# A change to a kernel

A Trainium2 kernel in raw Bass. Each change is traced through the code before it is run; then its result is given, and at the end why.

## The inputs

From the reference program:

~~~python
D_MODEL = 1024
BATCH = 1
SEQ = 512
DEPTH = 1
GRID_W = 64
NA_HEADS = 8
NA_HEAD_DIM = 64
NA_WIDTH = NA_HEADS * NA_HEAD_DIM
WIN_H_MAX = 8
WIN_W = 16
GLA_HEADS = 4
GLA_DK = 64
GLA_DV = 128
GLA_KEY_WIDTH = GLA_HEADS * GLA_DK
GLA_VAL_WIDTH = GLA_HEADS * GLA_DV
GLA_GATE_RANK = 16
GLA_GATE_NORMALIZER = 16.0
GLA_CHUNK = 64
MIX_WIDTH = NA_WIDTH + GLA_VAL_WIDTH
IN_SIZES = (NA_WIDTH, NA_WIDTH, NA_WIDTH, GLA_KEY_WIDTH, GLA_KEY_WIDTH, GLA_VAL_WIDTH, GLA_VAL_WIDTH, GLA_GATE_RANK, GLA_GATE_RANK)
IN_PROJ_WIDTH = sum(IN_SIZES)
N_GROUPS = 4
EXPERTS_PER_GROUP = 8
N_EXPERTS = N_GROUPS * EXPERTS_PER_GROUP
TOP_K_IN_GROUP = 2
D_FF_EXPERT = 512
RMS_EPS = 1e-6
kernel_name = 'hybrid_na_gla_hiermoe_encoder'
_drawn_inputs = setup_inputs
def setup_inputs(seed: int = 0) -> dict:
    key = jax.random.key(seed)
    ks = jax.random.split(key, 20)
    nrm = lambda k, shape, scale: jax.random.normal(k, shape, jnp.float32) * scale
    L = DEPTH
    return {
        'x': nrm(ks[0], (BATCH, SEQ, D_MODEL), 1.0),
        'norm_mix_g': 1.0 + nrm(ks[1], (L, D_MODEL), 0.01),
        'w_in': nrm(ks[2], (L, D_MODEL, IN_PROJ_WIDTH), D_MODEL ** -0.5),
        'w_g2_f': nrm(ks[3], (L, GLA_GATE_RANK, GLA_KEY_WIDTH), GLA_GATE_RANK ** -0.5),
        'b_g_f': nrm(ks[4], (L, GLA_KEY_WIDTH), 0.1),
        'w_g2_b': nrm(ks[5], (L, GLA_GATE_RANK, GLA_KEY_WIDTH), GLA_GATE_RANK ** -0.5),
        'b_g_b': nrm(ks[6], (L, GLA_KEY_WIDTH), 0.1),
        'gla_norm_g': 1.0 + nrm(ks[7], (L, GLA_DV), 0.01),
        'rpb': nrm(ks[8], (L, NA_HEADS, 2 * WIN_H_MAX - 1, 2 * WIN_W - 1), 0.02),
        'w_out': nrm(ks[9], (L, MIX_WIDTH, D_MODEL), MIX_WIDTH ** -0.5),
        'norm_ffn_g': 1.0 + nrm(ks[10], (L, D_MODEL), 0.01),
        'w_grp': nrm(ks[11], (L, D_MODEL, N_GROUPS), D_MODEL ** -0.5),
        'b_grp': nrm(ks[12], (L, N_GROUPS), 0.01),
        'w_exp': nrm(ks[13], (L, D_MODEL, N_EXPERTS), D_MODEL ** -0.5),
        'b_exp': nrm(ks[14], (L, N_EXPERTS), 0.01),
        'w_gate': nrm(ks[15], (L, N_EXPERTS, D_MODEL, D_FF_EXPERT), D_MODEL ** -0.5),
        'w_up': nrm(ks[16], (L, N_EXPERTS, D_MODEL, D_FF_EXPERT), D_MODEL ** -0.5),
        'w_down': nrm(ks[17], (L, N_EXPERTS, D_FF_EXPERT, D_MODEL), D_FF_EXPERT ** -0.5),
        'final_norm_g': 1.0 + nrm(ks[18], (D_MODEL,), 0.01),
    }
def setup_inputs(seed=0):
    import zlib
    import numpy as np
    out = dict(_drawn_inputs(seed))
    spreads = {}
    factors = {'norm_mix_g': 2.865,
     'b_g_f': 2.755,
     'gla_norm_g': 6.659,
     'rpb': 8.0,
     'norm_ffn_g': 3.817,
     'b_grp': 5.223,
     'b_exp': 5.499,
     'final_norm_g': 5.814}
    for name, (base, spread) in spreads.items():
        noise = np.random.default_rng([zlib.crc32(name.encode()), seed]).standard_normal(out[name].shape)
        drawn = base * np.exp(spread * noise) if base else spread * noise
        out[name] = __import__('jax').numpy.asarray(drawn.astype(out[name].dtype))
    for name, factor in factors.items():
        out[name] = (out[name] * factor).astype(out[name].dtype)
    return out
~~~

## The kernel

This version passes the check below. Parts that the changes do not touch are left out, as marked.

~~~python
from contextlib import ExitStack
import concourse.bass as bass
from concourse import mybir
ALU = mybir.AluOpType
ACT = mybir.ActivationFunctionType
AX = mybir.AxisListType
F32 = mybir.dt.float32
BF16 = mybir.dt.bfloat16
U32 = mybir.dt.uint32
I32 = mybir.dt.int32
P = 128
D = 1024
T = 512
TT = T // P
KC = D // P
GRID_W = 64
ROWS = T // GRID_W
# ... lines 18 to 29 left out
GLA_HEADS, DK, DV = 4, 64, 128
CHUNK = 64
NCH = T // CHUNK
HP = GLA_HEADS // 2
RANK = 16
# ... lines 35 to 38 left out
SLOTS = 64
# ... lines 40 to 43 left out
PIECES = 4
HALVED = range(25, LAST)
EPS = 1e-6
# ... lines 47 to 55 left out
IN_NQ, IN_NK, IN_NV, IN_GQK, IN_GV, IN_GR, IN_LR = 0, 512, 1024, 1536, 2048, 2560, 3072
def unit_bank(n):
    return 2 + n - GV_UNITS[0] if n in GV_UNITS else n % UNIT_BANKS
def landed(e, pieces_of_3):
    return sum(32 if n in HALVED else pieces_of_3 if n == 3 else 16 for n in range(e % SETS, e + 1, SETS))
def ff_chunk(k):
# ... lines 62 to 68 stand in the diff
        pbank = [ctx.enter_context(nc.psum_tensor(f"bank{i}", [P, 512], F32)) for i in range(8)]
        upper_b = ctx.enter_context(nc.sbuf_tensor("upper_b", [P, P], BF16))
        ones_b = ctx.enter_context(nc.sbuf_tensor("ones_b", [P, P], BF16))
        both_b = ctx.enter_context(nc.sbuf_tensor("both_b", [P, TT, EXPERTS], BF16))
        y_tok = nc.dram_tensor("y_tok", [2 * T * 2, D // 2], F32).ap()
        def sem(name):
            return ctx.enter_context(nc.semaphore(name))
        def at(kib, *shape):
            n = 1
            for s in shape:
                n *= s
            v = arena[:, words(kib):words(kib) + n]
            if len(shape) == 2:
                return v.rearrange("p (a b) -> p a b", b=shape[1])
            if len(shape) == 3:
                return v.rearrange("p (a b c) -> p a b c", b=shape[1], c=shape[2])
            return v
        hT = at(0, KC, T)
        w_buf = [at(16, KC, 512), at(32, KC, 512)]
        bias = at(48, NA_HEADS, 3, NKEY)
        na_v = at(72, 2 * BLOCKS - 1, 512)
        gz = at(78, 4, T)
        r_exp = at(78, TT, 512)
        gd = at(86, 4, T)
# ... lines 93 to 99 stand in the diff
        rpb_run = at(118, NA_HEADS, RPB_RUN)
        k_rel = at(118, 4, T)
        o_junk = at(126, 16, DV)
        hT_cols = at(110, KC, T)
        k_dec = at(126, 4, T)
        o_rows = at(126, TT, 512)
        w_og = [at(102, KC // 4, D), at(179, KC // 4, D)]
        w_on = at(112, KC // 2, D)
        q_exp = at(134, 4, T)
        scan_keep = at(140, T)
# ... lines 110 to 112 left out
        lr = at(142, T)
        probsT = [at(142, 4, P), at(195, 4, P)]
        x1 = at(144, TT, D)
        gla_gb = at(163, DV)
        s_prev = at(163, 4, NCH, DV)
# ... lines 118 to 124 stand in the diff
        gq = at(195, HP, T)
        gk = at(199, HP, T)
        st = at(195, 16, P)
        mask = at(203, 3, NKEY)
        w_lr = at(206, KC, 2 * RANK)
        gfb = at(128, D)
        wr_sb = at(203, KC, LG)
        small = at(160, 768)
        pos = [0]
        def take(n):
            v = small[:, pos[0]:pos[0] + n]
            pos[0] += n
            return v
        ident, upper, causal, iota, iota1 = take(128), take(128), take(64), take(SLOTS), take(SLOTS)
# ... lines 139 to 145 stand in the diff
        ssq2 = take(2 * TT).rearrange("p (t h) -> p t h", h=2)
        root2, rstd2 = take(TT), take(TT)
        ssq3, root3, rstd3 = take(TT), take(TT), take(TT)
        comb = take(2 * TT).rearrange("p (t k) -> p t k", k=2)
        most = take(1).bitcast(I32)
# ... lines 151 to 190 left out
        def down_unit(e):
            return at(unit_kib[(3 * e + 2) % UNITS], FC, D)
        got = [at(96, TT, D), at(112, TT, D)]
        res = at(16, TT, D)
        x2 = x1
        junk3 = at(0, TT, D)
# ... lines 197 to 213 left out
        g_hT = [at(64 + 4 * t, KC, P) for t in range(TT)]
        g_sil = at(132, FF)
        g_hid = at(134, FF)
# ... lines 217 to 230 stand in the diff
        e12_done, q_rel_done, k_rel_done, d3_done = sem("e12_done"), sem("q_rel_done"), sem("k_rel_done"), sem("d3_done")
        e3_done, dec_done, e4_done = sem("e3_done"), sem("dec_done"), sem("e4_done")
        k_dec_done, q_exp_done = sem("k_dec_done"), sem("q_exp_done")
# ... lines 234 to 269 left out
        x_d = x.rearrange("b (t p) d -> (b t) p d", p=P)
        out_d = out.rearrange("b (t p) d -> (b t) p d", p=P)
        win_d = w_in.rearrange("l (k p) n -> (l p) k n", p=P)
        wout_d = w_out.rearrange("l (k p) n -> (l p) k n", p=P)
        wg_d = w_gate.rearrange("e p (k f) -> e p k f", k=KC)
        wu_d = w_up.rearrange("e p (k f) -> e p k f", k=KC)
        wd_d = w_down.rearrange("l e (h p c) d -> (l e) p h (c d)", h=2, c=2)
        y_tok_d = y_tok.rearrange("(k t p h) d -> k t p (h d)", k=2, t=TT, h=2)
        def x1_by_chunk(t):
            return x1[:, t].rearrange("p (k q) -> p k q", k=KC)
        halves = [slice(0, KC // 2), slice(KC // 2, KC)]
        all_k = slice(0, KC)
        block = ctx.enter_context(nc.Block())
        groups = [("lr", None, IN_LR), ("gqk", 0, IN_GQK), ("gv", 1, IN_GV), ("gr", 0, IN_GR),
# ... lines 284 to 299 stand in the diff
            sp.dma_start(mask.rearrange("p a b -> p (a b)"), c_mask).then_inc(bias_in, 16)
            sp.dma_start(scan_keep, c_scan).then_inc(late_in, 16)
            sp.dma_start(gla_gb, gla_g.broadcast_to((P, DV))).then_inc(late_in, 16)
            sp.dma_start(b_r_sb, b_r.broadcast_to((P, LG))).then_inc(late_in, 16)
            sp.dma_start(tok_c, c_tok).then_inc(late_in, 16)
# ... lines 305 to 310 stand in the diff
            sp.wait_ge(bias_done, 3 * NA_HEADS)
            sp.dma_start(w_og[1], wout_d[:, 3 * KC // 4:]).then_inc(wog_in, 16)
            sp.dma_start(wr_sb, w_r).then_inc(g2_in, 16)
            sp.dma_start(gffn, g_ffn_T).then_inc(g2_in, 16)
# ... lines 315 to 322 left out
            sp.wait_ge(unit_done, 25)
# ... lines 324 to 344 left out
            for e in range(4, LAST):
# ... lines 346 to 349 left out
                if e in HALVED:
                    for ks, landed_in in ((halves[0], wg_in), (halves[1], wu_in)):
                        sp.dma_start(gate_unit(e)[:, ks], wg_d[e][:, ks]).then_inc(landed_in[e % SETS], 16)
                        sp.dma_start(up_unit(e)[:, ks], wu_d[e][:, ks]).then_inc(landed_in[e % SETS], 16)
# ... lines 354 to 358 left out
            for part in range(PIECES):
                ks = slice(part * KC // PIECES, (part + 1) * KC // PIECES)
                sp.dma_start(gate_unit(LAST)[:, ks], wg_d[LAST][:, ks]).then_inc(last_gu_in[part], 16)
                sp.dma_start(up_unit(LAST)[:, ks], wu_d[LAST][:, ks]).then_inc(last_gu_in[part], 16)
# ... lines 363 to 366 left out
            sp.dma_start(gfb, g_fin.broadcast_to((P, D))).then_inc(gf_in, 16)
# ... lines 368 to 373 left out
            general = sp.value_load(most[0:1, 0:1], min_val=0, max_val=T)
# ... lines 375 to 387 left out
            sp.wait_ge(out_stored, 16 * TT)
            sp.wait_ge(sooner_in, 16 * TT)
            for t in range(TT):
# ... lines 391 to 403 stand in the diff
                if n in GV_UNITS:
                    pe.wait_ge(z_done, n - GV_UNITS[0] + 1)
                elif n in GR_FIRST:
                    pe.wait_ge(unit_evicted, n - len(GV_UNITS) - UNIT_BANKS + 1)
                elif n >= UNIT_BANKS:
                    pe.wait_ge(unit_evicted, n - UNIT_BANKS + 1)
                for k in range(KC):
# ... lines 411 to 441 stand in the diff
                    tokens_stationary(g, t)
            pe.wait_ge(k_dec_done, 1)
            for m in range(4):
                if m >= 2:
                    pe.wait_ge(k_rows_done, m - 1)
                for t in range(TT):
                    mm = pe.transpose(pbank[6 + m % 2][:, t * P:(t + 1) * P], k_dec[:, m, t * P:(t + 1) * P], ident)
# ... lines 449 to 451 left out
            def scores(d):
                for j in range(NCH // 2):
                    for hp in range(HP):
                        for n in (2 * j, 2 * j + 1):
                            for par in range(2):
                                rows = slice(64 * par, 64 * par + 64)
                                c = (hp * (NCH // 2) + j) * CHUNK
                                mm = pe.matmul(pbank[2 + 2 * d + par][64 * (n % 2):64 * (n % 2) + 64, c:c + CHUNK],
                                               k_rel[rows, 2 * d + hp, n * CHUNK:(n + 1) * CHUNK],
                                               q_rel[rows, 2 * d + hp, n * CHUNK:(n + 1) * CHUNK], start=True, stop=True)
# ... lines 462 to 464 left out
            pe.wait_ge(win_in[4], 16)
            for s2 in range(4):
                weights_stationary(4, s2)
# ... lines 468 to 471 left out
                for s in (2 * s2, 2 * s2 + 1):
                    if s == NCH - 1:
                        continue
                    for hp in range(HP):
                        for d in range(2):
                            n = s if d == 0 else NCH - 1 - s
                            rows = slice(64 * (n % 2), 64 * (n % 2) + 64)
                            for par in range(2):
                                h = 2 * hp + par
                                mm = pe.matmul(
                                    pbank[6 + n % 2][64 * par:64 * par + 64, d * 256 + hp * DV:d * 256 + (hp + 1) * DV],
                                    k_rows[rows, 2 * d + hp, n // 2, par * DK:(par + 1) * DK],
                                    gv[rows, n // 2, h * DV:(h + 1) * DV], start=True, stop=True)
                    mm.then_inc(state_done, 1)
            pe.wait_ge(win_in[5], 16)
            for m in range(4):
                weights_stationary(5, m)
# ... lines 489 to 493 left out
            def o_cols(t, hp):
                return slice((t % 2) * 256 + hp * DV, (t % 2) * 256 + (hp + 1) * DV)
            for tp in range(TT // 2):
                for t in (2 * tp, 2 * tp + 1):
                    for hp in range(HP):
# ... lines 499 to 502 left out
                for t in (2 * tp, 2 * tp + 1):
                    for hp in range(HP):
                        for d in range(2):
                            for c in range(2):
# ... lines 507 to 509 left out
                                last = t == 2 * tp + 1 and hp == HP - 1 and (d == 1 or n == NCH - 1)
                                for par in range(2):
                                    rows = slice(64 * par, 64 * par + 64)
                                    mm = pe.matmul(o_bank(t, par)[64 * c:64 * c + 64, o_cols(t, hp)],
                                                   q_exp[rows, 2 * d + hp, n * CHUNK:(n + 1) * CHUNK],
                                                   s_prev[rows, 2 * d + hp, n], start=False, stop=last)
                mm.then_inc(o_done, 2)
            NU = PAIRS * BLOCKS
            def na_scores(i):
# ... lines 519 to 521 left out
                for par in range(2):
                    rows = slice(64 * par, 64 * par + 64)
                    k0 = KEY_START[b] * ROWS
                    mm = pe.matmul(pbank[2 + 2 * (i % 2) + par][:, 0:NKEY], na_q[rows, pair, b * P:(b + 1) * P],
                                   na_k[rows, pair, k0:k0 + NKEY], start=True, stop=True)
                mm.then_inc(s_done, 1)
            pe.wait_ge(win_in[6], 16)
# ... lines 529 to 532 left out
            pe.wait_ge(unit_evicted, 21)
            na_scores(0)
            na_scores(1)
            for h in range(GLA_HEADS):
                if h >= 2:
                    pe.wait_ge(yg_evicted, h - 1)
                for t in range(TT):
                    mm = pe.transpose(pbank[6 + h % 2][:, t * P:(t + 1) * P], o_rows[:, t, h * DV:(h + 1) * DV], ident)
# ... lines 541 to 545 left out
            pe.wait_ge(unit_evicted, 25)
# ... lines 547 to 665 left out
            def gate_up(e):
# ... lines 667 to 671 left out
                for k in range(KC):
# ... lines 673 to 676 left out
                    for half in range(2):
                        cols = slice(half * 256, (half + 1) * 256)
# ... lines 679 to 687 left out
            def hidden_T(e):
                pe.wait_ge(hid_done, e + 1)
                pe.nop(nofuse=True)
                for cc in range(2):
                    mm = pe.transpose(pbank[4][:, cc * P:(cc + 1) * P], hid[e % RING][:, cc:256:2], ident)
# ... lines 693 to 742 left out
            general = pe.value_load(most[0:1, 0:1], min_val=0, max_val=T)
            with pe.If(general > limit):
# ... lines 745 to 755 left out
                with pe.Fori(0, EXPERTS) as e:
                    pe.wait_ge(a_w, 48 * e + 48)
                    for t in range(TT):
# ... lines 759 to 766 left out
                        for k in range(FC):
                            mm = pe.transpose(pbank[3][:, k * P:(k + 1) * P], g_hid[:, ff_chunk(k)], ident)
# ... lines 769 to 774 left out
                        mm.then_inc(a_d, 1)
                        pe.wait_ge(a_acc, 2 * c + 3)
        @block.scalar
# ... lines 778 to 808 stand in the diff
            nc.scalar.activation(gE, gd, ACT.Exp, scale=-1.0).then_inc(expa_done, 1)
            act.wait_ge(expa_done, 1)
            nc.scalar.activation(gd, gE, ACT.Ln, bias=1.0).then_inc(softp_done, 1)
            gv_evict(5, 0)
            act.wait_ge(d1_done, 2)
            nc.scalar.activation(gE, gd, ACT.Exp, scale=1.0 / 16).then_inc(e12_done, 1)
            nc.scalar.activation(gz, gd, ACT.Exp, scale=-1.0 / 16).then_inc(e12_done, 1)
# ... lines 816 to 818 left out
            nc.scalar.activation(gE, gd, ACT.Exp, scale=1.0 / 16).then_inc(e3_done, 1)
            gbn = gb.rearrange("p m (n i) -> p m n i", i=CHUNK)
            nc.scalar.activation(dec[:, 0:2], gbn[:, 0:2, :, CHUNK - 1], ACT.Exp, scale=1.0 / 16).then_inc(dec_done, 1)
            nc.scalar.activation(dec[:, 2:4], gbn[:, 2:4, :, 0], ACT.Exp, scale=1.0 / 16).then_inc(dec_done, 1)
            act.wait_ge(k_rel_done, 1)
            nc.scalar.activation(gz, gb, ACT.Exp, scale=1.0 / 16).then_inc(e4_done, 1)
# ... lines 825 to 827 left out
            for t in range(TT):
                act.wait_ge(unit_done, 10 + t)
                nc.scalar.copy(rg[:, t], pbank[(9 + t) % 2][:])
                nc.scalar.activation(r_exp[:, t], pbank[(9 + t) % 2][:], ACT.Exp, scale=-1.0).then_inc(unit_evicted, 1)
            act.wait_ge(dec_done, 2)
            act.wait_ge(e4_done, 1)
            for m in range(4):
                act.wait_ge(kT_done, m + 1)
                nc.scalar.copy(k_rows[:, m].rearrange("p t j -> p (t j)"), pbank[6 + m % 2][:]).then_inc(k_rows_done, 1)
            act.wait_ge(scores_done, 2)
            act.wait_ge(st_zero, 1)
            for par in range(2):
                for c in range(2):
                    nc.scalar.copy(st[64 * c:64 * c + 64, par * 8:par * 8 + 8, 64 * c:64 * c + 64],
                                   pbank[4 + par][64 * c:64 * c + 64, :].rearrange("p (a i) -> p a i", i=CHUNK)
                                   ).then_inc(sb_copied, 1)
            for m in range(4):
                act.wait_ge(unit_done, 14 + m)
                nc.scalar.activation(na_q[:, m].rearrange("p (w r) -> p w r", r=ROWS),
                                     pbank[(13 + m) % 2][:].rearrange("p (r w) -> p w r", w=GRID_W),
                                     ACT.Identity, scale=NA_DIM ** -0.5).then_inc(unit_evicted, 1)
            act.wait_ge(k_dec_done, 1)
            for m in range(4):
                act.wait_ge(unit_done, 18 + m)
                nc.scalar.copy(na_k[:, m].rearrange("p (w r) -> p w r", r=ROWS),
                               pbank[(17 + m) % 2][:].rearrange("p (r w) -> p w r", w=GRID_W)).then_inc(unit_evicted, 1)
# ... lines 854 to 857 left out
            for t in range(TT):
                act.wait_ge(o_done, t // 2 * 2 + 2)
                for h in range(GLA_HEADS):
                    nc.scalar.activation(o_junk[:, 4 * t + h], o_slice(t, h), ACT.Square,
                                         accum_out=oss[:, t, h:h + 1]).then_inc(oss_done, 1)
            act.wait_ge(oms_done, 1)
            nc.scalar.activation(oroot, oss, ACT.Sqrt).then_inc(oroot_done, 1)
            def v_evict(b):
                act.wait_ge(unit_done, 22 + b)
                nc.scalar.copy(na_v[:, 2 * b], pbank[(21 + b) % 2][:]).then_inc(unit_evicted, 1)
            def na_exp(i):
                act.wait_ge(nmax_done, i + 1)
                for par in range(2):
                    nc.scalar.activation(probs[i % 4][:, par], probs[i % 4][:, par], ACT.Exp, bias=nmax[:, i, par:par + 1],
                                         accum_out=psum_[:, i, par:par + 1]).then_inc(exp_done, 1)
# ... lines 873 to 875 left out
            for h in range(GLA_HEADS):
                act.wait_ge(yg_done, h + 1)
                nc.scalar.copy(yT[:, 4 + h], pbank[6 + h % 2][:]).then_inc(yg_evicted, 1)
# ... lines 879 to 883 left out
            for i in range(2, NU + 4):
                if i - 2 < NU:
# ... lines 886 to 889 left out
                    nc.scalar.copy(probsT[u % 2].rearrange("p a b -> p (a b)"), pbank[6][:]).then_inc(pT_evicted, 1)
                if i < NU:
                    na_exp(i)
                if i >= 4 and (i - 4) % BLOCKS == BLOCKS - 1:
                    pair = (i - 4) // BLOCKS
                    act.wait_ge(pv_done, i - 3)
                    nc.scalar.copy(yT[:, pair].rearrange("p (r w) -> p w r", w=GRID_W),
                                   pbank[Y_BANK[pair % 2]][:].rearrange("p (w r) -> p w r", r=ROWS)).then_inc(yn_evicted, 1)
            def square(t, half):
                act.wait_ge(x1_done, 2 * t + half + 1)
                act.wait_ge(sumsq_done, TT + 2 * t + half)
                nc.scalar.activation(junk2, x1[:, t, half * 512:(half + 1) * 512], ACT.Square, scale=D ** -0.5,
                                     accum_out=ssq2[:, t, half:half + 1]).then_inc(sumsq_done, 1)
            def square_root(t):
                act.wait_ge(ms_done, TT + t + 1)
                nc.scalar.activation(root2[:, t:t + 1], ssq2[:, t, 0:1], ACT.Sqrt).then_inc(root_done, 1)
            def x1_T_evict(t):
# ... lines 907 to 909 left out
                nc.scalar.copy(hT2[t % 2][:, 0:4].rearrange("p a b -> p (a b)"), pbank[4][:]).then_inc(h2T_act, 1)
            def hi(t, half):
                act.wait_ge(x1_done, 2 * t + half + 1)
                nc.scalar.copy(h2_part[t][0][:, halves[half]], x1_by_chunk(t)[:, halves[half]]).then_inc(hi_done, 1)
            def mid(t, half):
                act.wait_ge(rest_done, 2 * t + half + 1)
                nc.scalar.copy(h2_part[t][1][:, halves[half]], rest2[t % 2][:, halves[half]]).then_inc(mid_done, 1)
# ... lines 917 to 953 left out
            def silu(e):
# ... lines 955 to 957 left out
                nc.scalar.activation(hid[e % RING], pbank[e % RING][:, 0:256], ACT.Silu,
                                     scale=rstd_slot[:, e:e + 1]).then_inc(sil_done, 1)
            def hidden_T_evict(e):
                act.wait_ge(ht_done, e + 1)
                nc.scalar.copy(hidT.rearrange("p c h t -> p (c h t)"), pbank[4][:, 0:256]).then_inc(ht_evicted, 1)
# ... lines 963 to 966 left out
            general = act.value_load(most[0:1, 0:1], min_val=0, max_val=T)
            with act.If(general > limit):
                for c in range(2 * TT):
                    act.wait_ge(a_T, c + 1)
                    for j in range(4):
                        k = 4 * (c % 2) + j
                        m = scaled_copy(g_hT[c // 2][:, k], pbank[0][:, j * P:(j + 1) * P], gffn[:, k:k + 1])
                    m.then_inc(a_copied, 1)
                with act.Fori(0, EXPERTS) as e:
                    for t in range(TT):
                        c = TT * e + t
                        act.wait_ge(a_gu, c + 1)
                        nc.scalar.activation(g_sil, pbank[1][:], ACT.Silu, scale=rstd2[:, t:t + 1]).then_inc(a_sil, 1)
                        act.wait_ge(a_T, c + 2 * TT + 1)
                        nc.scalar.copy(g_hidT.rearrange("p a b -> p (a b)"), pbank[3][:]).then_inc(a_copied, 1)
            for t in range(TT):
                act.wait_ge(x2_done, t + 1)
                nc.scalar.activation(junk3[:, t], x2[:, t], ACT.Square, accum_out=ssq3[:, t:t + 1]).then_inc(sumsq_done, 1)
                act.wait_ge(ms_done, 2 * TT + t + 1)
                nc.scalar.activation(root3[:, t:t + 1], ssq3[:, t:t + 1], ACT.Sqrt).then_inc(root_done, 1)
                if t < POOL_TILES:
                    act.wait_ge(rstd_done, 2 * TT + t + 1)
                    act.wait_ge(sumsq_done, 3 * TT + t + 1)
                    nc.scalar.activation(junk3[:, t], x2[:, t], ACT.Identity, scale=rstd3[:, t:t + 1]).then_inc(xr_done, 1)
        @block.vector
# ... lines 992 to 1013 stand in the diff
            dve.wait_ge(scan_done, 4)
            gb_n = gb.rearrange("p m (n i) -> p (m n) i", i=CHUNK)
            gd_n = gd.rearrange("p m (n i) -> p (m n) i", i=CHUNK)
# ... lines 1017 to 1019 left out
            for d in range(2):
                ref = CHUNK // 2 - 1 if d == 0 else CHUNK // 2
                tt(gd_n[:, d * half:(d + 1) * half], gb_n[:, d * half:(d + 1) * half], spread(gb_n, d, ref),
                   ALU.subtract).then_inc(d1_done, 1)
            def per_dir(v):
                return v.rearrange("p (d m) t -> p d (m t)", d=2)
            def same_dirs(v):
# ... lines 1027 to 1033 stand in the diff
                tt(gd_n[:, d * half:(d + 1) * half], spread(gb_n, d, CHUNK - 1 if d == 0 else 0),
                   gb_n[:, d * half:(d + 1) * half], ALU.subtract).then_inc(d3_done, 1)
            dve.wait_ge(e4_done, 1)
            tt(per_dir(q_exp), per_dir(gz), same_dirs(gq), ALU.mult).then_inc(q_exp_done, 1)
            for t in range(TT):
                dve.wait_ge(unit_evicted, 10 + t)
                nc.vector.tensor_scalar(r_exp[:, t], r_exp[:, t], 1.0, None, ALU.add).then_inc(r_step, 1)
                dve.wait_ge(r_step, 3 * t + 1)
                nc.vector.reciprocal(r_exp[:, t], r_exp[:, t]).then_inc(r_step, 1)
                dve.wait_ge(r_step, 3 * t + 2)
                tt(rg[:, t], rg[:, t], r_exp[:, t], ALU.mult).then_inc(r_step, 1)
# ... lines 1045 to 1047 left out
                tt(rv, rv, gain, ALU.mult).then_inc(rg_done, 1)
# ... lines 1049 to 1056 left out
            for s in range(NCH - 1):
# ... lines 1058 to 1060 left out
                for d in range(2):
                    n, nxt = (s, s + 1) if d == 0 else (NCH - 1 - s, NCH - 2 - s)
                    for hp in range(HP):
# ... lines 1064 to 1067 left out
                        else:
                            nc.vector.scalar_tensor_tensor(s_prev[:, m, nxt], s_prev[:, m, n], dec[:, m, n:n + 1], new,
                                                           ALU.mult, ALU.add).then_inc(state_used, 1)
            dve.wait_ge(oss_done, 16)
            nc.vector.tensor_scalar(oss, oss, 1.0 / DV, EPS, ALU.mult, ALU.add).then_inc(oms_done, 1)
            dve.wait_ge(oroot_done, 1)
            nc.vector.reciprocal(orstd, oroot).then_inc(orstd_done, 1)
# ... lines 1075 to 1082 left out
            def v_between(b):
                dve.wait_ge(unit_evicted, 22 + b)
# ... lines 1085 to 1094 left out
            tt(wr_sb, wr_sb, gffn.unsqueeze(2).broadcast_to((P, KC, LG)), ALU.mult).then_inc(router_ready, 1)
            dve.wait_ge(bias_done, 3 * NA_HEADS)
            def scale_probs(u):
                dve.wait_ge(exp_done, 2 * u + 2)
                nc.vector.reciprocal(rsum[:, u], psum_[:, u]).then_inc(rsum_done, 1)
                dve.wait_ge(rsum_done, u + 1)
                tt(probs[u % 4], probs[u % 4], rsum[:, u].unsqueeze(2).broadcast_to((P, 2, NKEY)), ALU.mult).then_inc(p_scaled, 1)
            for i in range(NU + 5):
# ... lines 1103 to 1107 left out
                if i % 2 == 0 and i >= 6:
                    j = i // 2 - 3
                    dve.wait_ge(og_done, j + 1)
                    xv = x1[:, j // 2, (j % 2) * 512:(j % 2 + 1) * 512]
                    tt(xv, xv, pbank[GLA_BANK[j]][:], ALU.add).then_inc(og_added, 1)
                if i < NU:
# ... lines 1114 to 1117 left out
                    for par in range(2):
                        tt(probs[i % 4][:, par], pbank[2 + 2 * (i % 2) + par][:, 0:NKEY], bias[:, 2 * pair + par, BIAS_VAR[b]],
                           ALU.add).then_inc(s_added, 1)
# ... lines 1121 to 1129 left out
            def route_groups(t0, t1):
                dve.wait_ge(lg_done, t1)
                for t in range(t0, t1):
                    nc.vector.scalar_tensor_tensor(lg[:, t], pbank[6 + t % 2][:, 0:LG], rstd2[:, t:t + 1], b_r_sb, ALU.mult,
                                                   ALU.add).then_inc(lg_evicted, 1)
# ... lines 1135 to 1141 left out
            def route_experts(t0, t1):
# ... lines 1143 to 1161 left out
                tt(both_b[:, ts], hot[0][:, ts], hot[1][:, ts], ALU.add).then_inc(both_done, n)
# ... lines 1163 to 1170 left out
            def split_rstd():
                tt(gexp, lg[:, :, 0:GROUPS], gtop[:, :, 0:1].broadcast_to((P, TT, GROUPS)), ALU.subtract).then_inc(cdiff_done, 1)
                tt(ediff, etop[:, :, 1:2], etop[:, :, 0:1], ALU.subtract).then_inc(cdiff_done, 1)
# ... lines 1174 to 1180 left out
            def residual(t, half):
                dve.wait_ge(wo_done, 2 * t + half + 1)
                xv = x1[:, t, half * 512:(half + 1) * 512]
                tt(xv, xv, pbank[2 * (t % 2) + half][:], ALU.add).then_inc(x1_done, 1)
            def mean_square(t):
                dve.wait_ge(sumsq_done, TT + 2 * (t + 1))
                nc.vector.scalar_tensor_tensor(ssq2[:, t, 0:1], ssq2[:, t, 0:1], EPS, ssq2[:, t, 1:2], ALU.add,
                                               ALU.add).then_inc(ms_done, 1)
            def inverse_root(t):
                dve.wait_ge(root_done, TT + t + 1)
                nc.vector.reciprocal(rstd2[:, t:t + 1], root2[:, t:t + 1]).then_inc(rstd_done, 1)
# ... lines 1192 to 1243 left out
            def slots_and_weights():
# ... lines 1245 to 1257 left out
                for k in range(2):
                    m = tt(by_expert[k][:, :, 0], hot[k], page[:, :, k:k + 1].broadcast_to((P, TT, EXPERTS)), ALU.mult)
# ... lines 1260 to 1262 left out
            def weights():
                dve.wait_ge(cexp_done, 1)
                then(nc.vector.tensor_reduce(gsum, gexp, AX.X, ALU.add))
                dve.wait_ge(cexp_done, 2)
                then(nc.vector.tensor_scalar(eden, eexp, 1.0, None, ALU.add))
                then(tt(eden, eden, gsum, ALU.mult))
                then(nc.vector.reciprocal(comb[:, :, 0:1], eden))
                then(tt(comb[:, :, 1:2], comb[:, :, 0:1], eexp, ALU.mult))
                tt(part, comb, later.broadcast_to((P, TT, 2)), ALU.mult)
                then(tt(comb_by, comb, sooner.broadcast_to((P, TT, 2)), ALU.mult))
                tt(comb_by[:, :, 0:1], comb_by[:, :, 0:1], part[:, :, 1:2], ALU.add)
                then(tt(comb_by[:, :, 1:2], comb_by[:, :, 1:2], part[:, :, 0:1], ALU.add))
            def rows_T_evict(e):
                dve.wait_ge(xt_done, e + 1)
                tt(xT, pbank[3][:].rearrange("p (k t) -> p k t", k=KC), gffn.unsqueeze(2).broadcast_to((P, KC, SLOTS)),
# ... lines 1278 to 1290 left out
            def join_destinations():
                dve.wait_ge(rows_summed, 1)
                nc.vector.tensor_reduce(rstd_slot, pbank[7][:, 2 * EXPERTS:5 * EXPERTS].rearrange("p (i e) -> p e i", i=3), AX.X,
                                        ALU.add).then_inc(rows_joined, 1)
                nc.vector.scalar_tensor_tensor(tab_f, pbank[7][:, 0:EXPERTS], 256.0, half_col.broadcast_to((P, EXPERTS)),
                                               ALU.mult, ALU.add).then_inc(rows_joined, 1)
                dve.wait_ge(rows_joined, 2)
                tt(tab_f, tab_f, pbank[7][:, EXPERTS:2 * EXPERTS], ALU.add).then_inc(rows_joined, 1)
# ... lines 1299 to 1310 left out
            def final_norm(t):
                dve.wait_ge(sumsq_done, 3 * TT + t + 1)
                nc.vector.tensor_scalar(ssq3[:, t:t + 1], ssq3[:, t:t + 1], 1.0 / D, EPS, ALU.mult, ALU.add).then_inc(ms_done, 1)
                dve.wait_ge(root_done, 2 * TT + t + 1)
                nc.vector.reciprocal(rstd3[:, t:t + 1], root3[:, t:t + 1]).then_inc(rstd_done, 1)
                dve.wait_ge(rstd_done, 2 * TT + t + 1)
# ... lines 1317 to 1321 left out
            general = dve.value_load(most[0:1, 0:1], min_val=0, max_val=T)
            with dve.If(general > limit):
                nc.vector.tensor_copy(ident_b, ident).then_inc(a_col, 1)
                dve.wait_ge(d_done, EXPERTS)
                for t in range(TT):
                    nc.vector.tensor_scalar(g_cw[:, t], hot[0][:, t], comb[:, t, 0:1], None, ALU.mult).then_inc(a_cw, 1)
                    dve.wait_ge(a_cw, 2 * t + 1)
                    nc.vector.scalar_tensor_tensor(g_cw[:, t], hot[1][:, t], comb[:, t, 1:2], g_cw[:, t], ALU.mult,
                                                   ALU.add).then_inc(a_cw, 1)
                nc.vector.tensor_copy(x2[:, 0, 0:1], x2[:, 0, 0:1]).then_inc(a_acc, 1)
                dve.wait_ge(a_cw, 2 * TT)
                with dve.Fori(0, EXPERTS) as e:
# ... lines 1334 to 1336 left out
                    for t in range(TT):
# ... lines 1338 to 1342 left out
                        for hf in range(2):
                            acc = x2[:, t, hf * 512:(hf + 1) * 512]
                            nc.vector.scalar_tensor_tensor(acc, pbank[4 + hf][:], g_col[:, t], acc, ALU.mult,
                                                           ALU.add).then_inc(a_acc, 1)
# ... lines 1347 to 1351 left out
            with dve.If(general < limit + 1):
                dve.wait_ge(sooner_in, 16 * TT)
                for t in range(TT):
                    nc.vector.scalar_tensor_tensor(got[0][:, t], got[0][:, t], comb_by[:, t, 0:1], x1[:, t], ALU.mult,
                                                   ALU.add).then_inc(x2_half, 1)
                for t in range(TT):
                    dve.wait_ge(x2_half, t + 1)
                    dve.wait_ge(later_in[t], 16)
                    nc.vector.scalar_tensor_tensor(x2[:, t], got[1][:, t], comb_by[:, t, 1:2], got[0][:, t], ALU.mult,
                                                   ALU.add).then_inc(x2_done, 1)
                    if t >= 1:
                        final_norm(t - 1)
# ... lines 1364 to 1369 stand in the diff
                    u0 = WIN_W - v * WIN_W // 2
                    first = rpb_run[:, h, RPB_RUN - 1 - u0:RPB_RUN - u0]
                    run = bass.AP(first.tensor, first.offset, [first.ap[0], [-1, KEY_W], [-RPB_W, ROWS]])
                    nc.gpsimd.tensor_tensor(bias[:, h, v].rearrange("p (j r) -> p j r", r=ROWS), run,
                                            mask[:, v].rearrange("p (j r) -> p j r", r=ROWS), ALU.add).then_inc(bias_done, 1)
            pool.wait_ge(bias_done, 3 * NA_HEADS)
            pool.wait_ge(e12_done, 2)
            pool.wait_ge(unit_evicted, 5)
            def per_dir(v):
                return v.rearrange("p (d m) t -> p d (m t)", d=2)
            keys = gk.rearrange("p m t -> p (m t)").unsqueeze(1).broadcast_to((P, 2, HP * T))
            nc.gpsimd.tensor_tensor(per_dir(k_rel), per_dir(gz), keys, ALU.mult).then_inc(k_rel_done, 1)
            pool.wait_ge(e3_done, 1)
            nc.gpsimd.tensor_tensor(per_dir(k_dec), per_dir(gE), keys, ALU.mult).then_inc(k_dec_done, 1)
            pool.wait_ge(q_exp_done, 1)
# ... lines 1385 to 1392 stand in the diff
            for t in range(TT):
                for half in range(2):
                    pool.wait_ge(mid_done, 2 * t + half + 1)
# ... lines 1396 to 1407 left out
def constants():
# ... lines 1409 to 1422 left out
    scan = np.ones((P, T), np.float32)
    scan[:, ::CHUNK] = 0
    tok = np.zeros((P, 2 * TT + 2), np.float32)
    tok[:, 0:TT] = np.arange(TT) - 4 * T // 256
    tok[:, TT:2 * TT] = tok[:, 0:TT] + 2 * T // 256
    tok[:, 2 * TT] = 2 * np.arange(P)
    tok[:, 2 * TT + 1] = 4 * T + (np.arange(P) >= SLOTS)
    return c, mask.reshape(P, -1), scan, tok
def chunk_rows(w):
    return w.reshape(EXPERTS, KC, P, FF).transpose(0, 2, 1, 3).reshape(EXPERTS, P, KC * FF)
def kernel(**inputs):
# ... lines 1434 to 1438 left out
    w_g2 = np.zeros((2 * RANK, 512), np.float32)
    w_g2[0:RANK, 0:256] = a["w_g2_f"][0]
    w_g2[RANK:, 256:512] = a["w_g2_b"][0]
# ... lines 1442 to 1447 stand in the diff
        "b_g": np.concatenate([a["b_g_f"][0], a["b_g_b"][0]]).reshape(4, P).T,
        "gla_g": a["gla_norm_g"],
        "g_mix": a["norm_mix_g"][0].reshape(KC, P).T,
        "w_out": a["w_out"],
        "g_ffn_T": a["norm_ffn_g"][0].reshape(KC, P).T,
        "w_r": np.concatenate([np.pad(a["w_grp"][0], ((0, 0), (0, 8 - GROUPS))), a["w_exp"][0]],
                              axis=1).reshape(KC, P, -1).transpose(1, 0, 2),
        "b_r": np.concatenate([np.pad(a["b_grp"], ((0, 0), (0, 8 - GROUPS)), constant_values=LOWEST), a["b_exp"]], axis=1),
        "w_gate": chunk_rows(a["w_gate"][0]), "w_up": chunk_rows(a["w_up"][0]), "w_down": a["w_down"],
        "g_fin": a["final_norm_g"].reshape(1, -1),
        "c_small": c_small, "c_mask": c_mask, "c_scan": c_scan, "c_tok": c_tok,
# ... lines 1459 to 1464 left out
    args.append(nc.dram_tensor("out0", (1, T, D), F32, kind="ExternalOutput").ap())
    mixer_and_moe(nc, *args)
    return run(nc, [arrays], core_ids=[0]).results[0]["out0"]
~~~

## The check

Each version is built for the chip and then run in the instruction-level simulator with its race detector on. The run must end, and the outputs must be finite and agree with the reference within bounds. A version can fail by a data race, a semaphore race, a deadlock, NaN or inf, wrong values, a read of memory that it has not written, or a refusal by the build. The simulator fills memory that was never written with NaN and refuses most reads of bytes that still belong to an earlier tile.

## Change 1, to the kernel above

~~~diff
--- before.py
+++ after.py
@@ -62,7 +62,7 @@
     return slice(256 * (k // 2) + k % 2, 256 * (k // 2) + 256, 2)
 def words(kib):
     return int(kib * 256)
-def mixer_and_moe(nc, x, rpb, w_in, w_g2, b_g, gla_g, g_mix, w_out, g_ffn_T, w_r, b_r, w_gate, w_up, w_down, g_fin,
+def mixer_and_moe(nc, x, x_T, rpb, w_in, w_g2, b_g, gla_g, g_mix, w_out, g_ffn_T, w_r, b_r, w_gate, w_up, w_down, g_fin,
                   c_small, c_mask, c_scan, c_tok, out, limit=SLOTS):
     with ExitStack() as ctx:
         arena = ctx.enter_context(nc.sbuf_tensor("arena", [P, words(219)], F32))
@@ -93,7 +93,11 @@
         na_q = at(86, PAIRS, T)
         gE = at(94, 4, T)
         na_k = at(94, PAIRS, T)
-        xs = at(102, TT, D)
+        x_raw = at(179, KC, T)
+        gx = at(144, KC, T)
+        sq = at(102, KC, T)
+        ones_f = at(78, P)
+        rstd_row, root_row, mean_row = at(72, T), at(74, T), at(76, T)
         gb = at(102, 4, T)
         k_rows = at(102, 4, TT, P)
         q_rel = at(110, 4, T)
@@ -118,7 +122,6 @@
         yT = at(163, KC, T)
         gv = at(179, TT, 512)
         rg = at(187, TT, 512)
-        junk = at(179, TT, D)
         h2_part = [[at(179 + 6 * t + 2 * i, D // 2).bitcast(BF16).rearrange("p (k q) -> p k q", k=KC) for i in range(3)]
                    for t in range(TT)]
         junk2 = at(209, D // 2)
@@ -139,7 +142,6 @@
         gmix, bg = take(8), take(4)
         b_r_sb = take(LG)
         gffn = take(KC)
-        ssq, root, rstd = take(TT), take(TT), take(TT)
         dec = take(4 * NCH).rearrange("p (m n) -> p m n", m=4)
         oss, oroot, orstd = (take(16).rearrange("p (t h) -> p t h", t=TT) for _ in range(3))
         nmax, psum_, rsum = (take(32).rearrange("p (u h) -> p u h", h=2) for _ in range(3))
@@ -217,14 +219,15 @@
         g_hidT = at(136, FC, P)
         g_cw = at(138, TT, EXPERTS)
         g_col = at(139, TT, 1)
-        x_in_sb = [sem(f"x_in_sb{t}") for t in range(TT)]
+        x_raw_in = [sem(f"x_raw_in{c}") for c in range(KC // 2)]
+        x_in_sb = sem("x_in_sb")
         late_in = sem("late_in")
         consts_in, bias_in = sem("consts_in"), sem("bias_in")
         win_in = [sem(f"win_in{g}") for g in range(7)]
         og_done, og_added, wog_in, router_ready = sem("og_done"), sem("og_added"), sem("wog_in"), sem("router_ready")
         sumsq_done, ms_done, root_done, rstd_done = sem("sumsq_done"), sem("ms_done"), sem("root_done"), sem("rstd_done")
-        xs_done, small_in = sem("xs_done"), sem("small_in")
-        xT_done, hT_act, hT_vec = sem("xT_done"), sem("hT_act"), sem("hT_vec")
+        sq_done, sq_added = sem("sq_done"), sem("sq_added")
+        gx_done, hT_done, lr_in = sem("gx_done"), sem("hT_done"), sem("lr_in")
         unit_done, unit_evicted = sem("unit_done"), sem("unit_evicted")
         gates_done, z_done, abs_done, expa_done = sem("gates_done"), sem("z_done"), sem("abs_done"), sem("expa_done")
         softp_done, g_done, scan_done, d1_done = sem("softp_done"), sem("g_done"), sem("scan_done"), sem("d1_done")
@@ -284,16 +287,17 @@
                   ("nq", 1, IN_NQ), ("nk", 0, IN_NK), ("nv", 1, IN_NV)]
         @block.sync
         def _(sp):
-            for t in range(TT):
-                sp.dma_start(x1[:, t], x_d[t]).then_inc(x_in_sb[t], 16)
-                if t == 0:
-                    sp.dma_start(small[:, 0:448], c_small).then_inc(small_in, 16)
-            sp.dma_start(gmix, g_mix).then_inc(consts_in, 16)
+            sp.dma_start(gmix, g_mix).then_inc(x_raw_in[0], 16)
+            for c in range(KC // 2):
+                sp.dma_start(x_raw[:, 2 * c:2 * c + 2], x_T[:, 2 * c:2 * c + 2]).then_inc(x_raw_in[c], 16)
+            sp.dma_start(w_lr, win_d[:, :, IN_LR:IN_LR + 2 * RANK]).then_inc(lr_in, 16)
+            for c in range(2):
+                ks = slice(c * KC // 2, (c + 1) * KC // 2)
+                sp.dma_start(w_buf[0][:, ks], win_d[:, ks, IN_GQK:IN_GQK + 512]).then_inc(win_in[c], 16)
             sp.dma_start(bg, b_g).then_inc(consts_in, 16)
-            sp.dma_start(w_lr, win_d[:, :, IN_LR:IN_LR + 2 * RANK]).then_inc(win_in[0], 16)
             sp.dma_start(gE[:, 0], w_g2).then_inc(consts_in, 16)
-            for g in (1, 2):
-                sp.dma_start(w_buf[groups[g][1]], win_d[:, :, groups[g][2]:groups[g][2] + 512]).then_inc(win_in[g], 16)
+            sp.dma_start(small[:, 0:448], c_small).then_inc(consts_in, 16)
+            sp.dma_start(w_buf[groups[2][1]], win_d[:, :, groups[2][2]:groups[2][2] + 512]).then_inc(win_in[2], 16)
             for h in range(NA_HEADS):
                 run = bass.AP(rpb.tensor, h * RPB_H * RPB_W, [[1, BLK_W], [RPB_W, ROWS], [1, RPB_RUN]])
                 sp.dma_start(rpb_run[:, h], run).then_inc(bias_in, 16)
@@ -305,6 +309,9 @@
             for g in range(3, 7):
                 sp.wait_ge(unit_done, 1 + 4 * (g - 2))
                 sp.dma_start(w_buf[groups[g][1]], win_d[:, :, groups[g][2]:groups[g][2] + 512]).then_inc(win_in[g], 16)
+                if g == 3:
+                    sp.wait_ge(hT_done, KC)
+                    sp.dma_start(x1, x_d.rearrange("t p d -> p t d")).then_inc(x_in_sb, 16)
             sp.wait_ge(state_done, NCH - 1)
             sp.dma_start(w_og[0], wout_d[:, KC // 2:3 * KC // 4]).then_inc(wog_in, 16)
             sp.wait_ge(o_done, TT)
@@ -391,13 +398,13 @@
                 sp.wait_ge(later_in[t], 16)
         @block.tensor
         def _(pe):
-            pe.wait_ge(small_in, 16)
-            for t in range(TT):
-                pe.wait_ge(xs_done, t + 1)
-                for k in range(KC):
-                    m = pe.transpose(pbank[k][:, t * P:(t + 1) * P], xs[:, t, k * P:(k + 1) * P], ident)
-                    if t == TT - 1:
-                        m.then_inc(xT_done, 1)
+            def mean_rows(c):
+                pe.wait_ge(sq_added, c + 1)
+                mm = pe.matmul(pbank[7][:], ones_f, sq[:, 2 * c], start=(c == 0), stop=(c == KC // 2 - 1))
+                if c == KC // 2 - 1:
+                    mm.then_inc(sumsq_done, TT)
+            for c in range(KC // 2 - 1):
+                mean_rows(c)
             count = [0]
             def unit(lhs, rhs):
                 n = count[0]
@@ -411,31 +418,35 @@
                     m = pe.matmul(pbank[unit_bank(n)][:], lhs(k), rhs(k), start=(k == 0), stop=(k == KC - 1))
                 m.then_inc(unit_done, 1)
                 count[0] += 1
-            def weights_stationary(g, m):
+            def weights_stationary(g, m, rows=hT):
                 w = w_buf[groups[g][1]]
-                unit(lambda k: w[:, k, m * P:(m + 1) * P], lambda k: hT[:, k])
+                unit(lambda k: w[:, k, m * P:(m + 1) * P], lambda k: rows[:, k])
             def tokens_stationary(g, t):
                 w = w_buf[groups[g][1]]
                 unit(lambda k: hT[:, k, t * P:(t + 1) * P], lambda k: w[:, k])
             def columns_stationary(g, b):
                 w = w_buf[groups[g][1]]
                 unit(lambda k: hT_cols[:, k, b * P:(b + 1) * P], lambda k: w[:, k])
-            pe.wait_ge(win_in[0], 16)
+            pe.wait_ge(lr_in, 16)
             for k in range(KC):
+                if k == KC // 2:
+                    mean_rows(KC // 2 - 1)
                 j = 32 * (k % 4)
-                pe.wait_ge(hT_act if k % 2 else hT_vec, k // 2 + 1)
-                m = pe.matmul(pbank[0][j:j + 32], w_lr[:, k], hT[:, k], start=(k < 4), stop=(k >= 4))
+                pe.wait_ge(gx_done, k + 1)
+                m = pe.matmul(pbank[0][j:j + 32], w_lr[:, k], gx[:, k], start=(k < 4), stop=(k >= 4))
             m.then_inc(unit_done, 1)
             count[0] += 1
+            pe.wait_ge(win_in[0], 16)
             pe.wait_ge(win_in[1], 16)
-            weights_stationary(1, 0)
+            weights_stationary(1, 0, gx)
             pe.wait_ge(unit_evicted, 1)
             pe.wait_ge(consts_in, 48)
             for m in range(4):
                 pe.matmul(pbank[2 + m][:], gE[:, 0, m * P:(m + 1) * P], lr,
                           start=True, stop=True).then_inc(gates_done, 1)
             for m in range(1, 4):
-                weights_stationary(1, m)
+                weights_stationary(1, m, gx)
+            pe.wait_ge(hT_done, KC)
             for g in (2, 3):
                 pe.wait_ge(win_in[g], 16)
                 for t in range(TT):
@@ -778,31 +789,18 @@
         def _(act):
             def scaled_copy(dst, src, scale):
                 return nc.scalar.activation(dst, src, ACT.Identity, scale=scale)
-            for t in range(TT):
-                act.wait_ge(x_in_sb[t], 16)
-                nc.scalar.activation(junk[:, t], x1[:, t], ACT.Square, accum_out=ssq[:, t:t + 1]).then_inc(sumsq_done, 1)
-                act.wait_ge(ms_done, t + 1)
-                nc.scalar.activation(root[:, t:t + 1], ssq[:, t:t + 1], ACT.Sqrt).then_inc(root_done, 1)
-            act.wait_ge(consts_in, 48)
-            for k in range(1, KC, 2):
-                act.wait_ge(xT_done, k + 1)
-                scaled_copy(hT[:, k], pbank[k][:], gmix[:, k:k + 1]).then_inc(hT_act, 1)
-            def gla_q_evict(n, m):
-                act.wait_ge(unit_done, n + 1)
-                dst = gq[:, m] if m < HP else gk[:, m - HP]
-                scaled_copy(dst, pbank[n % 2][:], DK ** -0.5 if m < HP else 1.0).then_inc(unit_evicted, 1)
+            for k in range(KC):
+                act.wait_ge(x_raw_in[k // 2], 32 if k < 2 else 16)
+                nc.scalar.activation(sq[:, k], x_raw[:, k], ACT.Square, scale=D ** -0.5).then_inc(sq_done, 1)
+            act.wait_ge(ms_done, TT)
+            nc.scalar.activation(root_row, mean_row, ACT.Sqrt).then_inc(root_done, TT)
             def gv_evict(n, t):
                 act.wait_ge(unit_done, n + 1)
+                act.wait_ge(unit_evicted, n)
                 nc.scalar.copy(gv[:, t], pbank[unit_bank(n)][:]).then_inc(unit_evicted, 1)
-            act.wait_ge(sumsq_done, TT)
-            act.wait_ge(unit_done, 1)
-            nc.scalar.copy(lr, pbank[0][:]).then_inc(unit_evicted, 1)
-            gla_q_evict(1, 0)
             for m in range(4):
                 act.wait_ge(gates_done, m + 1)
                 nc.scalar.activation(gz[:, m], pbank[2 + m][:], ACT.Identity, bias=bg[:, m:m + 1]).then_inc(z_done, 1)
-            for m in range(1, 4):
-                gla_q_evict(1 + m, m)
             act.wait_ge(z_done, 4)
             nc.scalar.activation(gd, gz, ACT.Abs).then_inc(abs_done, 1)
             act.wait_ge(abs_done, 1)
@@ -992,22 +990,31 @@
         def _(dve):
             def tt(out_, a, b, op):
                 return nc.vector.tensor_tensor(out_, a, b, op)
-            for t in range(TT):
-                dve.wait_ge(sumsq_done, t + 1)
-                nc.vector.tensor_scalar(ssq[:, t:t + 1], ssq[:, t:t + 1], 1.0 / D, EPS, ALU.mult, ALU.add).then_inc(ms_done, 1)
-                dve.wait_ge(root_done, t + 1)
-                nc.vector.reciprocal(rstd[:, t:t + 1], root[:, t:t + 1]).then_inc(rstd_done, 1)
-                dve.wait_ge(rstd_done, t + 1)
-                nc.vector.tensor_scalar(xs[:, t], x1[:, t], rstd[:, t:t + 1], None, ALU.mult).then_inc(xs_done, 1)
-            dve.wait_ge(small_in, 16)
-            dve.wait_ge(consts_in, 48)
-            for k in range(0, KC, 2):
-                dve.wait_ge(xT_done, k + 1)
-                nc.vector.tensor_scalar(hT[:, k], pbank[k][:], gmix[:, k:k + 1], None, ALU.mult).then_inc(hT_vec, 1)
+            nc.vector.memset(ones_f, 1.0)
+            for c in range(KC // 2):
+                dve.wait_ge(x_raw_in[c], 32 if c == 0 else 16)
+                for k in (2 * c, 2 * c + 1):
+                    nc.vector.tensor_scalar(gx[:, k], x_raw[:, k], gmix[:, k:k + 1], None, ALU.mult).then_inc(gx_done, 1)
+                dve.wait_ge(sq_done, 2 * (c + 1))
+                tt(sq[:, 2 * c], sq[:, 2 * c], sq[:, 2 * c + 1], ALU.add).then_inc(sq_added, 1)
+            dve.wait_ge(sumsq_done, TT)
+            nc.vector.tensor_scalar(mean_row, pbank[7][:], EPS, None, ALU.add).then_inc(ms_done, TT)
+            dve.wait_ge(root_done, TT)
+            nc.vector.reciprocal(rstd_row, root_row).then_inc(rstd_done, TT)
+            dve.wait_ge(rstd_done, TT)
+            dve.wait_ge(unit_done, 1)
+            tt(lr, pbank[0][:], rstd_row, ALU.mult).then_inc(unit_evicted, 1)
+            for m in range(4):
+                dve.wait_ge(unit_done, 2 + m)
+                dst = gq[:, m] if m < HP else gk[:, m - HP]
+                nc.vector.scalar_tensor_tensor(dst, pbank[(1 + m) % 2][:], DK ** -0.5 if m < HP else 1.0, rstd_row, ALU.mult,
+                                               ALU.mult).then_inc(unit_evicted, 1)
             dve.wait_ge(softp_done, 1)
             nc.vector.scalar_tensor_tensor(gz, gz, 0.0, gd, ALU.min, ALU.subtract).then_inc(g_done, 1)
             dve.wait_ge(g_done, 1)
             dve.wait_ge(late_in, 64)
+            dve.wait_ge(consts_in, 48)
+            dve.wait_ge(x_in_sb, 16)
             for m in range(4):
                 src, dst = (gz[:, m], gb[:, m]) if m < 2 else (gz[:, m, ::-1], gb[:, m, ::-1])
                 nc.vector.tensor_tensor_scan(dst, scan_keep, src, 0.0, ALU.mult, ALU.add).then_inc(scan_done, 1)
@@ -1027,7 +1034,6 @@
                 return v.rearrange("p m t -> p (m t)").unsqueeze(1).broadcast_to((P, 2, HP * T))
             dve.wait_ge(e12_done, 1)
             dve.wait_ge(unit_evicted, 3)
-            dve.wait_ge(xT_done, KC)
             tt(per_dir(q_rel), per_dir(gE), same_dirs(gq), ALU.mult).then_inc(q_rel_done, 1)
             dve.wait_ge(e12_done, 2)
             for d in range(2):
@@ -1364,6 +1370,10 @@
                 final_norm(TT - 1)
         @block.gpsimd
         def _(pool):
+            pool.wait_ge(rstd_done, TT)
+            pool.wait_ge(gx_done, KC)
+            for k in range(KC):
+                nc.gpsimd.tensor_tensor(hT[:, k], gx[:, k], rstd_row, ALU.mult).then_inc(hT_done, 1)
             pool.wait_ge(bias_in, 16 * NA_HEADS + 16)
             for h in range(NA_HEADS):
                 for v in range(3):
@@ -1385,8 +1395,7 @@
             pool.wait_ge(k_dec_done, 1)
             nc.gpsimd.memset(st, 0.0).then_inc(st_zero, 1)
             pool.wait_ge(scores_done, 2)
-            pool.wait_ge(hT_act, KC // 2)
-            pool.wait_ge(hT_vec, KC // 2)
+            pool.wait_ge(hT_done, KC)
             for k in range(KC):
                 nc.gpsimd.tensor_copy(hT_cols[:, k].rearrange("p (w r) -> p w r", r=ROWS),
                                       hT[:, k].rearrange("p (r w) -> p w r", w=GRID_W)).then_inc(cols_done, 1)
@@ -1442,6 +1451,7 @@
     c_small, c_mask, c_scan, c_tok = constants()
     ins = {
         "x": a["x"],
+        "x_T": a["x"].reshape(T, KC, P).transpose(2, 1, 0),
         "rpb": np.pad(a["rpb"][0, :, ::-1, ::-1].reshape(-1), (RPB_PAD, 64)),
         "w_in": a["w_in"],
         "w_g2": np.tile(w_g2, (4, 1)),
~~~

### Trace

1. The hunks in order.
   - Signature: gains `x_T`.
   - Arena: `xs` and `junk` go. New views are `x_raw` 179–195 KiB, `gx` 144–160, `sq` 102–118, `ones_f` 78–78.5, `rstd_row` 72–74, `root_row` 74–76, `mean_row` 76–78.
   - `small`: loses 12 words.
   - Semaphores: `x_raw_in` (4), one `x_in_sb`, `sq_done`, `sq_added`, `gx_done`, `hT_done`, `lr_in` replace nine old ones.
   - SP: loads are reordered, and x1 is loaded late.
   - PE: transposes become `mean_rows` into bank 7, and the lr and gqk units read `gx`.
   - ACT: squares and one root; the lr and gqk evictions leave.
   - DVE: builds `gx`, `rstd_row`, `lr`, `gq` and `gk`; the `xT_done` wait before the `q_rel` multiply goes.
   - Pool: builds hT and has a new wait.
   - Host: builds `x_T`.

2. Values.
   - `x_T` is `reshape(T, KC, P).transpose(2, 1, 0)`, i.e. [P, KC, T], feature k*128+p, token on the free axis. It matches `x_raw`, and the dict order matches the signature.
   - Square with `scale=D ** -0.5` gives x²/1024. DVE adds chunks 2c and 2c+1, and four ones-matmuls sum partitions, so every row of bank 7 holds the mean over 1024 features.
   - `EPS` is added, then root, then reciprocal. `gx` is x·g, and a token scale commutes with a contraction over features. So lr, q and k scaled along the free axis by `rstd_row` are right; q keeps `DK ** -0.5` and k takes 1.0.

3. First loads. gmix and x chunk 0 share `x_raw_in[0]`, total 32, and both readers wait 32 for k<2; chunks 1 to 3 wait 16. Does `small[:, 0:448]` overwrite gmix? The first five takes are 128+128+64+64+64 = 448, so gmix starts after them. `consts_in` now counts bg, w_g2 and small: 48, the value waited for.

4. Is `ones_f` ready for PE? `nc.vector.memset(ones_f, 1.0)` has no increment. PE waits `sq_added >= 1`, which comes from a DVE add two tensor_scalars later. The Trainium skill gives VectorE a strict FIFO queue, where the next op normally starts after the pipe empties and one intervening op removes stale reads. The memset is ordered before the add completes. gz overwrites 78 KiB only after `gates_done`, which PE raises after `mean_rows`; matmuls complete in order. Closed.

5. sq handshake. c=0: ACT writes sq[0], sq[1] (`sq_done` 2), DVE waits 2 and adds, `sq_added` is 1. c=3: waits 8, `sq_added` is 4. PE runs c=0..2, then lr k=0..3, then c=3, then k=4..7. Could the open group in bank 7 be cleared by the starts in bank 0? A start clears only its own bank and quadrants, so no; lr's four groups lie in four quadrants, each opened at k<4 and closed at k+4.

6. Norm chain. PE adds 4 to `sumsq_done`; DVE waits 4, adds 4 to `ms_done`; ACT waits 4, adds 4 to `root_done`; DVE waits, adds 4 to `rstd_done` and waits before using the row. Later waits start at TT+1 in the same units, so offsets stand. The later increments by other engines descend from x1 work after this chain, so no early one can meet the first wait.

7. `unit_evicted` now has two incrementers. DVE gives 1 (lr) and 2..5 (gqk, banks 1, 0, 1, 0, against `unit_done` 2..5). PE unit 2 waits 1, unit 3 waits 2, unit 4 waits 3, matching the banks. Can an ACT increment stand in for a DVE one? `act.wait_ge(unit_evicted, n)` makes unit 5's eviction wait for 5, so ACT only brings 6 onward. The later gv_evict calls are in left-out lines; ascending order fits the printed counts. GR units 9 and 10 wait 4 and 5: their banks 1 and 0 were last read at evictions 4 and 5. Closed by that added wait.

8. Operands. `scalar_tensor_tensor` and the lr multiply each have one PSUM input, which VectorE permits. Pool's hT multiply is SBUF only. `ones_f` and sq are fp32 with a 512-column output, one bank.

9. Does x1 land on live `gx`? Readers are PE lr and units 1–4, and Pool's hT. The x1 DMA follows `unit_done >= 5` and `hT_done >= 8`, covering both; the writer DVE precedes via `gx_done`. lr at 142–144 is outside. DVE waits `x_in_sb` 16 before the scans and therefore before its additions to x1; ACT's `square` follows `x1_done`.

10. Does that DVE wait form a cycle? It needs SP past `unit_done` 5 and `hT_done` 8. Of the evictions, units 1–4 need only those of lr and gqk, which DVE issues earlier; gates need lr and `consts_in`; Pool's hT is its first work and needs `rstd_done` and `gx_done`, both earlier on DVE. SP issues x1 before its wait for `unit_done` 9. No cycle.

11. Other reuse.
   - x_raw 179–195 against gv: DVE's last read precedes `unit_evicted` 5, and ACT's own reads are covered by its `ms_done` wait, which follows `sq_done` 8 through DVE and PE; rg comes later.
   - sq 102–118 against gb and q_rel, both DVE: PE's reads ended before `sumsq_done`, awaited, which replaces the removed `xT_done` wait.
   - rpb_run starts at 118, where sq ends. Bias ends at 72: 8·3·256·4 B is 24 KiB from 48, with NKEY 256.
   - `rstd_row` against na_v: na_v is written at unit 21 or later, and PE passed `hT_done` 8 before unit 5.
   - w_buf[0] for group 3 follows `unit_done` 5.

12. Waits removed with their blocks. PE's `small_in` for ident: `consts_in` 48 precedes the first remaining transpose. ACT's bg read: `gates_done` carries PE's `consts_in` wait. DVE has its own added wait. DVE reads its own gq after `unit_evicted` 3, which includes gq[1]. PE waits for all hT before unit 5, and Pool has `hT_done` before hT_cols. Semaphores grow by one net; the total lies in left-out lines and cannot be formed.

13. Forecast: no fault found. The riskiest access is the x1 load over `gx`, closed by `sp.wait_ge(hT_done, KC)` behind `unit_done` 5; next is the mixed `unit_evicted` count, closed by `act.wait_ge(unit_evicted, n)`. A pass is expected, with residual risk in the unseen gv calls.

Verdict before the run: it passes the check (chance of passing: 86 in 100).

### Result

The version passed the check.

## Why change 1 passed

A near version failed with a data race:

~~~text
RaceCondition: Single-core race (core 0)
WRITE(arena) without proper synchronization with prior op READ(arena) which is Pool instruction #6, but this WRITE is only synchronized with Pool instructions through #4. The current op is SDMA packets on HWDGE queue of SP (qSPDynamicHW) engines 0,1,2,3,4,5,6,7,8,9,10,11,12,13,14,15 (#26 on engine 0).
Prior Instruction I-7312 :  PL TensorTensor wait:S[gx_done]>=8 out=[dt.float32@arena_set:[[56064, 128], [1, 512]]] in=[dt.float32@arena_set+36864:[[56064, 128], [1, 512]], dt.float32@arena_set+18432:[[56064, 128], [1, 512]]] op=AluOpType.mult  update:S[hT_done]++1
[cut]
~~~

From that version to this one:

~~~diff
--- before.py
+++ after.py
@@ -311,4 +311,5 @@
                 sp.dma_start(w_buf[groups[g][1]], win_d[:, :, groups[g][2]:groups[g][2] + 512]).then_inc(win_in[g], 16)
                 if g == 3:
+                    sp.wait_ge(hT_done, KC)
                     sp.dma_start(x1, x_d.rearrange("t p d -> p t d")).then_inc(x_in_sb, 16)
             sp.wait_ge(state_done, NCH - 1)
~~~

`x1` and `gx` share 144 to 160 KiB, so the late x load is the riskiest access. `gx` has two late readers: PE, through the lr matmuls and units 1 to 4, and Pool, through `nc.gpsimd.tensor_tensor(hT[:, k], gx[:, k], rstd_row, ALU.mult)`. DVE, its writer, finishes each chunk before either reads it.

SP's `unit_done` wait has value 5 at `g == 3` and covers PE's reads. It does not cover Pool: PE's own `pe.wait_ge(hT_done, KC)` stands after unit 4, so the count 5 can arrive while Pool is still multiplying. `sp.wait_ge(hT_done, KC)` closes this, since `hT_done` reaches 8 only when all eight Pool reads have completed.

The near version lacks exactly that line. Its message names a Pool TensorTensor waiting on `gx_done` >= 8 with an input at word 36864, which is 144 KiB and so `gx[:, 0]`, and another at word 18432, which is 72 KiB and so `rstd_row`. The blamed write is a DMA on SP's queue, ordered only after Pool instruction #4 while the read is #6. The rule, shown by the message, is that an overwrite must be ordered after every earlier read; the overlap is from the code. The added wait makes no cycle: Pool's multiplies need only `rstd_done` and `gx_done`, which DVE raises without x1.

The trace in hindsight. The forecast was right. Step 9 decided it: it lists both readers of `gx` and matches each to an SP wait, and step 13 names that access as the riskiest.

Step 6 is false in "Later waits start at TT+1": ACT's `act.wait_ge(sumsq_done, TT + 2 * t + half)` starts at TT, which is 4, for t = 0 and half = 0. The verdict stands, because `x1_done` is awaited just before it.

Step 7 rests partly on left-out lines: the later `gv_evict` calls and the values of `UNIT_BANKS` and `GR_FIRST`. Step 11 takes `NKEY` as 256 without a printed constant, though the 3 KiB between `mask` at 203 and `w_lr` at 206 fits it. The pass settles these doubts for the simulator; behaviour on the chip is not run.

To carry over. When a load is moved late onto a buffer that now holds an intermediate, list every engine that reads the intermediate and check that the issuing queue waits for each, directly or through another engine's wait; a count from one reader, such as `unit_done`, says nothing of another that runs beside it and that it had not yet waited for.
